# A change to a kernel

A Trainium2 kernel in Tile. Each change is traced through the code before it is run; then its result is given, and at the end why.

## The inputs

From the reference program:

~~~python
D_MODEL = 1024
BATCH = 1
SEQ = 1024
DEPTH = 2
N_MIXERS = 2
GDN_HEADS = 8
GDN_HEAD_DIM = 128
GDN_DIM = GDN_HEADS * GDN_HEAD_DIM
GDN_CONV = 4
GDN_CHUNK = 64
S5_DIM = D_MODEL
S5_GROUP = 16
S5_GROUPS = S5_DIM // S5_GROUP
S5_STATE = 64
S5_CHUNK = 128
XA_HEADS = 4
XA_HEAD_DIM = 128
XA_DIM = XA_HEADS * XA_HEAD_DIM
MEM_LEN = 256
D_FF = 4 * D_MODEL
MIX_DIM = GDN_DIM + XA_DIM
GDN_IN = 4 * GDN_DIM + 2 * GDN_HEADS + XA_DIM
S5_IN = S5_DIM + XA_DIM
DN_ALPHA = (2 * DEPTH) ** 0.25
DN_BETA = (8 * DEPTH) ** -0.25
LN_EPS = 1e-5
RMS_EPS = 1e-6
N_GDN_LAYERS = (DEPTH + N_MIXERS - 1) // N_MIXERS
N_S5_LAYERS = DEPTH // N_MIXERS
kernel_name = "hybrid_gdn_s5_memxattn_deepnorm"
~~~

The reference program's inputs, by name, type and shape:

~~~text
x: float32 [1, 1024, 1024]
mem: float32 [1, 256, 1024]
w_kv_mem: float32 [2, 1024, 1024]
w_o: float32 [2, 1536, 1024]
ln1_g: float32 [2, 1024]
ln1_b: float32 [2, 1024]
ln2_g: float32 [2, 1024]
ln2_b: float32 [2, 1024]
mlp_w1: float32 [2, 1024, 4096]
mlp_w2: float32 [2, 4096, 1024]
gdn_w_in: float32 [1, 1024, 4624]
gdn_conv_w: float32 [1, 4, 3072]
gdn_a_log: float32 [1, 8]
gdn_dt_bias: float32 [1, 8]
gdn_norm_g: float32 [1, 128]
s5_w_in: float32 [1, 1024, 1536]
s5_a_re: float32 [1, 64, 64]
s5_a_im: float32 [1, 64, 64]
s5_b_re: float32 [1, 64, 64, 16]
s5_b_im: float32 [1, 64, 64, 16]
s5_c_re: float32 [1, 64, 16, 64]
s5_c_im: float32 [1, 64, 16, 64]
s5_log_dt: float32 [1, 64]
s5_d: float32 [1, 1024]
s5_w_glu: float32 [1, 1024, 1024]
s5_b_glu: float32 [1, 1024]
~~~

## The kernel

This version passes the check below. Parts that the changes do not touch are left out, as marked.

~~~python
import math
from contextlib import ExitStack
import numpy as np
import concourse.bass as bass
import concourse.tile as tile
from concourse import mybir
from concourse.masks import make_identity
F32 = mybir.dt.float32
F32R = mybir.dt.float32r
AF = mybir.ActivationFunctionType
ALU = mybir.AluOpType
AX = mybir.AxisListType
P = 128
T = 1024
D = 1024
KT = D // P
HALF = 512
# ... lines 18 to 20 left out
def f32(ap):
    return ap.bitcast(F32)
class Trunk:
# ... lines 24 to 33 left out
        self.ps = ctx.enter_context(tc.tile_pool(name="ps", bufs=1, space=bass.MemoryType.PSUM))
# ... lines 35 to 46 left out
    def settle(self, first, last, reach=0.0, ahead=15.0, passes=1, margin=0.0, late=0.0, hold=1e3, stay=(0.0, 0.0), turn_=0.0):
        E = mybir.EngineType
# ... lines 49 to 53 left out
        before = set().union(*[uses(i) for i in traced[:k0]])
# ... lines 55 to 92 left out
        for x, i in enumerate(ins):
            new, big, shared = [], 1, i.engine in (E.DVE, E.Pool)
# ... lines 95 to 138 left out
        after, then = [[] for _ in ins], [[] for _ in ins]
# ... lines 140 to 144 left out
        held, next_ = {}, [[] for _ in ins]
# ... lines 146 to 156 left out
        sets = [{AF.Exp: 0, AF.Tanh: 0, AF.Sin: 1, AF.Gelu_apprx_tanh: 2, AF.Sigmoid: 3}.get(i.func) if i.opcode == "Activation" else None for i in ins]
# ... lines 158 to 161 left out
        for _ in range(passes):
# ... lines 163 to 178 left out
            for t in turn:
                held = sum(1 for nm in users if self.home[nm][:2] == t and nm in before)
# ... lines 181 to 183 left out
            def room(x):
# ... lines 185 to 193 left out
            ready, wait = [0.0] * n, [len(d | f) for d, f in zip(deps, follow)]
# ... lines 195 to 269 left out
    def price(self, i, big):
        E = mybir.EngineType
# ... lines 272 to 283 left out
        if i.engine == E.PE:
# ... lines 285 to 289 left out
            part = i.outs[0].bass_ap.ap[0][1] / P
# ... lines 291 to 296 left out
        if i.engine == E.Activation:
            bank = self.home.get(i.ins[0].bass_ap.tensor.name, "s")[0] == "ps"
# ... lines 299 to 315 left out
    def tile(self, tag, shape, dt=F32, nm="t"):
        self.uid += 1
        t = self.sp.tile(shape, dt, tag=tag, name=f"{nm}_{self.uid}", bufs=self.TAGS[tag])
        self.home[t.tensor.name] = "sp", tag, self.TAGS[tag]
        return t
    def psum(self, tag="mm", nm="ps", shape=(P, HALF)):
        self.uid += 1
        t = self.ps.tile(list(shape), F32, tag=tag, name=f"{nm}_{self.uid}", bufs=self.BANKS[tag])
        self.home[t.tensor.name] = "ps", tag, self.BANKS[tag]
        return t
    def load_raw(self, src, nm="raw"):
        r = self.tile("raw", [P, 1024], F32, nm)
        self.nc.sync.dma_start(r, src)
        return r
    def load_split(self, src, tag, nm):
        nc = self.nc
        r = self.load_raw(src, nm + "r")
        hi = self.tile(tag, [P, 1024], F32R, nm + "h")
        lo = self.tile(tag, [P, 1024], F32R, nm + "l")
        nc.scalar.copy(hi, r)
        nc.vector.tensor_tensor(lo, r, f32(hi), op=ALU.subtract)
        return hi, lo
    def load_split2(self, src, tag, nm):
        nc = self.nc
        r = self.load_raw(src, nm + "r")
        out = []
        for c in range(2):
            hi = self.tile(tag, [P, HALF], F32R, nm + "h")
            lo = self.tile(tag, [P, HALF], F32R, nm + "l")
            s = r[:, c * HALF:(c + 1) * HALF]
            nc.scalar.copy(hi, s)
            nc.vector.tensor_tensor(lo, s, f32(hi), op=ALU.subtract)
            out.append((hi, lo))
        return out
    def mm3(self, ps, a, b, start, stop, onto=False):
        mm = self.nc.tensor.matmul
        mm(ps, a[0], b[0], start=start, stop=False, skip_group_check=onto)
        mm(ps, a[0], b[1], start=False, stop=False, skip_group_check=onto)
        mm(ps, a[1], b[0], start=False, stop=stop, skip_group_check=onto)
    def new_xT(self):
        return [self.new_half(h) for h in range(2)]
    def new_half(self, h):
        return tuple(self.tile("xT", [P, KT, HALF], F32R, f"xT{p}{h}") for p in "hl")
    def proj_half(self, w, xT, h, nm, banks=("mm",)):
        self.proj += 1
        ps = self.psum(banks[self.proj % len(banks)], nm)
        for k in range(KT):
            t, c = (w[k // 4], k % 4) if isinstance(w, list) else (w, k)
            c = slice(c * P, (c + 1) * P)
            self.mm3(ps, (t[0][:, c], t[1][:, c]), (xT[h][0][:, k, :], xT[h][1][:, k, :]), k == 0, k == KT - 1)
        return ps
    def proj_fm(self, src, xT, evac, nm, banks=("mm",)):
# ... lines 368 to 412 left out
        t = self.tile("xT", [P, 4, 1024], dt, nm)
# ... lines 414 to 465 left out
        ps = self.psum("pa", "xt", (P, 4, P))
# ... lines 467 to 472 left out
        for hi, lo in outs:
# ... lines 474 to 479 left out
        hi, lo = xT[tau // 4]
# ... lines 481 to 489 left out
            t = [self.tile("w1", [P, 2, HALF], F32R, "xB") for _ in range(4)]
            return [t[0:2], t[2:4]]
        t = self.tile("xT", [P, 2, 4, HALF], F32R, "xB")
# ... lines 493 to 503 left out
        hi = self.tile(tag, [P, HALF], F32R, nm + "h")
        lo = self.tile(tag, [P, HALF], F32R, nm + "l")
        nc.scalar.copy(hi, s)
        nc.vector.tensor_tensor(lo, s, f32(hi), op=ALU.subtract)
# ... lines 508 to 510 left out
        o = self.tile("h4", [P, HALF], F32, "hid") if self.home[x.tensor.name][0] == "ps" else x
# ... lines 512 to 523 left out
            A11 = self.tile("h4", [P, HALF], F32, "hid")
# ... lines 525 to 533 left out
        p1 = self.tile("h3", [P, HALF], F32, "p1")
# ... lines 535 to 548 left out
    def mlp_weights(self, i, n, more):
# ... lines 550 to 560 left out
        A21, A22 = (self.tile("h4", [P, HALF], F32, "w1r") for _ in range(2))
        for c, o in enumerate((A21, A22)):
            self.nc.sync.dma_start(o, self.a["w1"][i, 2 * n + 1][:, c * HALF:(c + 1) * HALF])
        new = lambda nm: self.tile("h3", [P, HALF], F32, nm)
# ... lines 565 to 572 left out
        O = {}
# ... lines 574 to 581 left out
    def mlp_pair(self, n, O, B, ahead, held):
        nc = self.nc
        V = nc.vector
        new = lambda nm: self.tile("h3", [P, HALF], F32, nm)
        X = {1: "11", 2: "21", 3: "22", 4: "n4", 5: "t1", 6: "t2", 7: "t3"}
        go = lambda m, ps, start: self.block(ps, O[m], B[X[m]], start)
# ... lines 588 to 656 left out
    def mlp_first(self, i, B, ahead, side):
        held = []
        self.layer = i
        O = self.mlp_weights(i, 0, not ahead)
        for n in range(16):
            nxt = self.mlp_weights(i, n + 1, n + 1 >= 4) if n < 15 else None
            self.mlp_pair(n, O, B, ahead, held)
            O = nxt
# ... lines 665 to 668 left out
        self.sets = [("mm", "mm", "pi", "po"), ("pa", "pa", "pa", "sc")]
# ... lines 670 to 678 left out
    def mlp_round(self, i, r, pairs, xd, acc, side):
# ... lines 680 to 684 left out
        r1, r2, t2 = self.quad(F32, "wr"), [], []
        for j, n in enumerate(pairs):
            if j == 4:
                r1.append(self.tile("raw", [P, 1024], F32, "wr"))
            w2(n, 0, r1[j])
        def source(m, j, n):
# ... lines 691 to 693 left out
                r2.append(self.tile("w1" if j < 4 else "raw", [P, 1024], F32, "wr"))
                w2(n, 1, r2[j])
            if m == 6:
                sub(r1[j][:, L], r1[j][:, R], r1[j][:, L])
                t2.append(acc["t2"][:, j] if j < 4 else self.tile("h4", [P, HALF], F32, "t2"))
# ... lines 699 to 706 left out
        left = {1: 0, 2: 1, 3: 6, 4: 2, 5: 3, 6: 4, 7: 5}
        into = {1: 0, 6: 1, 2: 0, 7: 3, 5: 3, 4: 2, 3: 1}
        held, fresh = {}, {0, 1, 2, 3}
        if "t2" not in acc:
            acc["t2"] = self.tile("xT", [P, 4, HALF], F32, "t2")
        for at, m in enumerate((1, 2, 6, 5, 7, 3, 4)):
            own, onto = at % 2, m in (6, 7, 4, 3)
            if not onto:
                held[own] = [self.psum(t, f"q{m}") for t in self.sets[own]]
            bank = held[own]
            for j, n in enumerate(pairs):
                s = self.tile("h3", [P, HALF], F32, "hr")
# ... lines 719 to 731 left out
                    x = self.tile("h4", [P, HALF], F32, "xr")
# ... lines 733 to 738 left out
    def operand(self, s, nm):
        nc = self.nc
        hi = self.tile("h2", [P, HALF], F32R, nm + "h")
        lo = self.tile("h1", [P, HALF], F32R, nm + "l")
        nc.scalar.copy(hi, s)
        nc.vector.tensor_tensor(lo, s, f32(hi), op=ALU.subtract)
        return hi, lo
# ... lines 746 to 750 left out
            r = self.tile("raw", [P, 1024], F32, "hr")
# ... lines 752 to 756 left out
                    both = self.tile("w1", [P, 2, HALF], F32R, "hk")
                    hi, lo = both[:, 0], both[:, 1]
                else:
                    hi, lo = (self.tile(("h3", "h4")[x], [P, HALF], F32R, "hk") for x in range(2))
# ... lines 761 to 785 left out
        early = self.tile("h1", [P, 3 * P], F32, "early")
# ... lines 787 to 798 left out
        self.bd = self.tile("h4", [P, 8, 64], F32, "bd")
        self.iv = self.tile("h4", [P, HALF], F32, "iv")
        self.zi = self.tile("h4", [P, 8, 64], F32, "zi")
# ... lines 802 to 814 left out
    def load_xT(self, wba, wt, part):
        nc = self.nc
        rows = self.x_rows
        raw = [t[:, n, :] for t in rows for n in range(4)]
        wr = self.tile("raw", [P, 1024], F32, "wir")
# ... lines 820 to 825 left out
        first = {0: slice(0, 256), 1: slice(256, 512), 3: slice(512, 1024)}
# ... lines 827 to 838 left out
        xT = self.new_xT()
        w0 = [self.tile("w1", [P, 1024], F32R, "wi" + "hl"[n]) for n in range(2)]
# ... lines 841 to 873 left out
    def gdn_load_x(self):
        nc = self.nc
        wba = self.tile("h1", [P, KT * 16], F32, "wba")
        wt = self.tile("h1", [P, KT, 2, 16], F32R, "wbah")
        ba = self.tile("h1", [P, 8, 16], F32, "ba")
        pt = self.psum("pa", "bat", (P, 8, 32))
        pss = [self.psum(("po", "sc")[h], "ba") for h in range(2)]
        def part(h, xT, k):
            ps = pss[h]
            nc.tensor.matmul(ps[:32, :], wt[:, k].rearrange("p s c -> p (s c)"), xT[h][0][:, k, :], start=k == 0, stop=False)
            nc.tensor.matmul(ps[:16, :], wt[:, k, 0, :], xT[h][1][:, k, :], start=False, stop=k == KT - 1)
        xT, w0 = self.load_xT(wba, wt, part)
# ... lines 886 to 890 left out
            bt = self.tile("h1", [P, HALF], F32, "baT")
# ... lines 892 to 902 left out
    def gates(self, ba):
        nc = self.nc
        G = lambda n: self.small.pop().rearrange("p (t h) -> p t h", t=8)
# ... lines 906 to 917 left out
        tmp = self.tile("h1", [P, 4, 8, 8], F32, "tmp")
# ... lines 919 to 946 left out
        gs = self.tile("h1", [P, P], F32, "gcT")
        gr = self.tile("h1", [P, 2, 8, 4], F32, "gcr")
# ... lines 949 to 963 left out
    def conv_silu(self, m, xT, outs, tag, w=None):
# ... lines 965 to 967 left out
        def evac(h, ps):
            b = h * HALF
            nc.scalar.copy(cv[:, 3 + b:3 + b + HALF], ps)
            o = outs[h]
            w = self.cw[:, m, :]
            nc.scalar.activation(o, ps, AF.Copy, scale=w[:, 3:4])
            for j in range(3):
                nc.vector.scalar_tensor_tensor(o, cv[:, b + j:b + j + HALF], w[:, j:j + 1], o, op0=ALU.mult, op1=ALU.add)
            th = self.tile(tag, [P, HALF], F32, "th")
            nc.scalar.activation(th, o, AF.Tanh, scale=0.5)
            nc.vector.scalar_tensor_tensor(o, th, 1.0, o, op0=ALU.add, op1=ALU.mult)
# ... lines 979 to 991 left out
    def gdn_keys(self, h, xT, w=None):
# ... lines 993 to 1013 left out
        kd = self.tile("h1", [P, 4, P], F32, "kd")
# ... lines 1015 to 1021 left out
        n = self.tile("h1", [P, 4, P], F32, "NT")
# ... lines 1023 to 1037 left out
    def gdn_inverse_(self, h0):
        nc = self.nc
        V, G = nc.vector, nc.gpsimd
        X = self.tile("h5", [P, HALF], F32, "X1")
        Y = self.tile("h5", [P, HALF], F32, "X2")
# ... lines 1043 to 1064 left out
        T21 = Y[:, 64:128].rearrange("p (i c) -> p i c", i=8)
        V.tensor_tensor(wv, bc(T8[:, 1], 2), bc(Z, 1), op=ALU.mult)
        V.tensor_reduce(T21, wv, axis=AX.X, op=ALU.add)
# ... lines 1068 to 1109 left out
    def gdn_invert_tiles(self, h):
# ... lines 1111 to 1114 left out
        bank = lambda: self.psum("pi", "iv", (P, 8, 64))
        mm = lambda *a: nc.tensor.matmul(*a, start=True, stop=True)
        flat = lambda x: x.rearrange("p t c -> p (t c)")
        copy = (nc.scalar.copy, V.tensor_copy)
        nm = self.tile("h4", [P, HALF], F32, "nm")
# ... lines 1120 to 1123 left out
        for hf in range(2):
# ... lines 1125 to 1132 left out
        ps = bank()
# ... lines 1134 to 1142 left out
        ps, pt = bank(), self.psum("pa", "iv", (P, 8, 64))
# ... lines 1144 to 1148 left out
        TT = self.TT[h] = [self.tile("h3", [P, 4, P], F32, "iv") for _ in range(2)]
        V.tensor_copy(v0, ps[:, 0:4])
        for hf in range(2):
# ... lines 1152 to 1155 left out
        ps, pt = bank(), self.psum("pa", "iv", (P, 8, 64))
# ... lines 1157 to 1159 left out
        x = self.tile("h4", [P, 8, 64], F32, "x2")
# ... lines 1161 to 1163 left out
        ps = bank()
        for t in range(8):
            mm(ps[q[t % 2], t // 2], x[q[1], t], TT[t // 4][q[1], t % 4, q[1]])
        for hf in range(2):
# ... lines 1168 to 1182 left out
        d = self.tile("h2", [P, 4, P], F32, "Dq")
# ... lines 1184 to 1203 left out
    def gdn_gate(self, h, xT):
        nc = self.nc
        self.zs[h] = []
        def evac(hf, ps):
            th = self.tile("h2", [P, HALF], F32, "thz")
            nc.scalar.activation(th, ps, AF.Tanh, scale=0.5)
            zc = self.tile("h2", [P, HALF], F32, "zc")
            nc.scalar.copy(zc, ps)
            nc.vector.scalar_tensor_tensor(th, th, 1.0, zc, op0=ALU.add, op1=ALU.mult)
            self.zs[h].append(th)
        return self.proj_steps(self.a["w_in"][24 + h], xT, evac, "wz")
    def gdn_projections(self, h, xT):
# ... lines 1216 to 1221 left out
        self.qT[h] = [self.tile("h2", [P, HALF], F32, "qT") for _ in range(2)]
        self.qe[h] = []
        queries = self.conv_silu(h, xT, self.qT[h], "h2")
        for hf in range(2):
# ... lines 1226 to 1231 left out
        self.vT[h] = [self.tile("h2", [P, HALF], F32, "vT") for _ in range(2)]
        values = self.conv_silu(16 + h, xT, self.vT[h], "h2")
        gate = self.gdn_gate(h, xT)
        for hf in range(2):
# ... lines 1236 to 1242 left out
        for hf in range(2 * more):
# ... lines 1244 to 1246 left out
    def gdn_fill(self, h, xT, wait=0.0):
# ... lines 1248 to 1261 left out
    def gdn_recur(self, h):
# ... lines 1263 to 1267 left out
            kd = [self.tile("h3", [P, 4, P], F32, "kdl") for _ in range(2)]
# ... lines 1269 to 1271 left out
        for hf in range(2):
            nc.sync.dma_start(kd[hf], self.kdd[h, hf])
        S = None
        for hf in range(2):
            po = self.psum("po", "po", (P, 4, P))
            for t in range(4):
# ... lines 1278 to 1281 left out
                else:
# ... lines 1283 to 1286 left out
                    nc.tensor.matmul(po[:, t, :], qe[hf][:, t * P:(t + 1) * P], S, start=True, stop=False)
                    yield
                pe = self.psum("sc", "pe", (P, P))
# ... lines 1290 to 1292 left out
                yield
                if tt < 7:
                    pS = self.psum("sc", "pS", (P, P))
# ... lines 1296 to 1301 left out
                nc.tensor.matmul(po[:, t, :], at[:, tt, :], e, start=S is None, stop=True)
# ... lines 1303 to 1305 left out
                if t < 3:
                    yield
            so = self.sso[:, 4 * hf:4 * hf + 4, h]
            on = self.tile("h3", [P, 4, P], F32, "on")
            nc.scalar.copy(on, po)
# ... lines 1311 to 1317 left out
            yield
    def gdn_out_last(self):
        nc = self.nc
        while self.outs:
            h, hf, on = self.outs.pop()
            pt = self.psum("pi", "ot", (P, 4, P))
            for t in range(4):
                nc.tensor.transpose(pt[:, t, :], on[:, t, :], self.ident)
            oT = self.tile("h3", [P, 8, 64], F32, "oT")
            nc.vector.scalar_tensor_tensor(oT.rearrange("p s n -> p n s"), pt.rearrange("p t (n s) -> p (t n) s", s=8), self.ng,
                                           self.zs[h][hf].rearrange("p (n s) -> p n s", s=8), op0=ALU.mult, op1=ALU.mult)
            nc.sync.dma_start(self.cat[h * P:(h + 1) * P].rearrange("d (s n) -> d s n", s=8)[:, :, 64 * hf:64 * hf + 64], oT)
    def mem_kv(self, i, kv, front):
        nc = self.nc
        mh, ml = [], []
        for c in range(2):
            r = self.load_raw(self.a["memT"][:, c * 1024:(c + 1) * 1024], "mem")
            for q in range(2):
# ... lines 1336 to 1339 left out
                else:
                    hi = self.tile("h5" if front else "h2", [P, 2, 256], F32R, "memh")
                    lo = self.tile("h5" if front else "h2", [P, 2, 256], F32R, "meml")
                nc.scalar.copy(hi.rearrange("p k m -> p (k m)"), s)
                nc.vector.tensor_tensor(lo.rearrange("p k m -> p (k m)"), s, f32(hi.rearrange("p k m -> p (k m)")), op=ALU.subtract)
                mh.append(hi)
                ml.append(lo)
        q4 = self.quad(F32R, "kv")
        kh, kl = (x.rearrange("p (h m) -> p h m", h=4) for x in q4[0:2])
        vh, vl = (x.rearrange("p (m d) -> p m d", m=2) for x in q4[2:4])
        kv.extend((kh, kl, vh, vl))
        for h in range(4):
            two = not front and h % 2 == 0
            w = self.load_split2(self.a["wk"][i, h], "h3", "wk") if two else [self.load_split(self.a["wk"][i, h], "w1", "wk")]
            ps = self.psum("mm", "mk")
            for k in range(KT):
                v, c = (w[k // 4], k % 4) if two else (w[0], k)
                c = slice(c * P, (c + 1) * P)
                self.mm3(ps[:, :256], (v[0][:, c], v[1][:, c]), (mh[k // 2][:, k % 2, :], ml[k // 2][:, k % 2, :]), k == 0, k == KT - 1)
            nc.scalar.copy(kh[:, h, :], ps[:, :256])
            nc.vector.tensor_tensor(kl[:, h, :], ps[:, :256], f32(kh[:, h, :]), op=ALU.subtract)
            yield
        pv = [self.psum(b, "mv") for b in (("pi", "sc") if front else ("po", "sc"))]
        for c in range(4):
            w = self.load_split(self.a["wv"][i, c], "w1", "wv")
            for m in range(2):
                for j in range(2):
                    k = 2 * c + j
                    s, t = slice(j * HALF, (j + 1) * HALF), slice(m * P, (m + 1) * P)
                    self.mm3(pv[m], (mh[c][:, j, t], ml[c][:, j, t]), (w[0][:, s], w[1][:, s]), k == 0, k == KT - 1)
            if c == 3:
                for m in range(2):
                    nc.scalar.copy(vh[:, m, :], pv[m])
                    nc.vector.tensor_tensor(vl[:, m, :], pv[m], f32(vh[:, m, :]), op=ALU.subtract)
            yield
    def attend_q(self, src, xT, tags):
        nc = self.nc
        w = self.load_split(src, "w1", "wq")
        for hf in range(2):
            ps = self.proj_half(w, xT, hf, "wq")
# ... lines 1380 to 1386 left out
            nc.vector.tensor_tensor(lo, ps, f32(hi), op=ALU.subtract)
            yield hi, lo
    def attend_s(self, q, kv, h, tags, banks):
        nc = self.nc
        kh, kl = kv[:2]
        scale = P ** -0.5
        pp = []
        for c in range(2):
            ps = self.psum(banks[c], "sc", (P, 2, 256))
            for j in range(2):
                t = slice((2 * c + j) * P, (2 * c + j + 1) * P)
                self.mm3(ps[:, j, :], (q[0][:, t], q[1][:, t]), (kh[:, h, :], kl[:, h, :]), True, True)
            mx = self.tile("st", [P, 6], F32, "mx")
            nc.vector.tensor_reduce(mx[:, 0:2], ps, axis=AX.X, op=ALU.max)
            nc.vector.tensor_scalar(mx[:, 0:2], mx[:, 0:2], -scale, None, op0=ALU.mult)
            p = self.tile(tags[2], [P, 2, 256], F32, "p")
            for j in range(2):
                nc.scalar.activation(p[:, j, :], ps[:, j, :], AF.Exp, bias=mx[:, j:j + 1], scale=scale, accum_out=mx[:, 2 + j:3 + j])
            nc.vector.reciprocal(mx[:, 4:6], mx[:, 2:4])
            for j in range(2):
# ... lines 1407 to 1417 stand in the diff
            lo = self.tile(tags[4], [P, HALF], F32R, "pTl")
            nc.scalar.copy(hi, ps)
            nc.vector.tensor_tensor(lo, ps, f32(hi), op=ALU.subtract)
            pt.append((hi, lo))
        return pt
    def attend_v(self, pt, kv, h, hf, permute):
        vh, vl = kv[2:]
        ps = self.psum("mm", "pv")
        d = slice(h * P, (h + 1) * P)
        for m in range(2):
            self.mm3(ps, (vh[:, m, d], vl[:, m, d]), pt[m], m == 0, m == 1)
        self.keep_rows(8 + h, hf, ps, permute)
    def keep_rows(self, k, hf, ps, permute):
        nc = self.nc
        o = self.tile("h3", [P, 8, 64], F32, "ct")
        rows = self.cat[k * P:(k + 1) * P]
        if permute:
            nc.scalar.copy(o.rearrange("p s n -> p n s"), ps.rearrange("p (n s) -> p n s", s=8))
            nc.sync.dma_start(rows.rearrange("d (s n) -> d s n", s=8)[:, :, 64 * hf:64 * hf + 64], o)
        else:
            of = o.rearrange("p s n -> p (s n)")
            nc.scalar.copy(of, ps)
            nc.sync.dma_start(rows[:, hf * HALF:(hf + 1) * HALF], of)
    def out_proj(self, i, y, done, early):
        nc = self.nc
        tags = iter(["h2"] * 9 + ["h3"] * 7 + ["h4"] * 2)
        wk, hk = [], [[], [], []]
        def part(src, hi, lo, tag):
            r = self.tile(tag, [P, HALF], F32, "or")
            nc.sync.dma_start(r, src)
            nc.scalar.copy(hi, r)
            nc.vector.tensor_tensor(lo, r, f32(hi), op=ALU.subtract)
        def weights(j):
            wk.append([])
            for c in range(2):
                wk[j].append([self.tile(next(tags), [P, HALF], F32R, "ow") for _ in range(2)])
                part(self.a["w_o"][i, 5 + j][:, c * HALF:(c + 1) * HALF], *wk[j][c], "h3")
        def row(j, h, hi, lo, tag):
            hk[j].append((hi, lo))
            part(self.cat[(5 + j) * P:(6 + j) * P, h * HALF:(h + 1) * HALF], hi, lo, tag)
        for took in self.out_seven(i, y, early):
            if took == "early":
                ch = self.tile("xT", [P, 6, HALF], F32R, "oc")
                weights(0)
                for j in range(2):
                    row(j, 0, ch[:, 2 * j], ch[:, 2 * j + 1], "h3")
            elif took == "late":
                weights(1)
                weights(2)
                row(2, 0, ch[:, 4], ch[:, 5], "h3")
            else:
                yield took
        for j in range(3):
            row(j, 1, *[self.tile(next(tags), [P, HALF], F32R, "oc") for _ in range(2)], "raw")
        for tau in range(8):
            yield from self.acc_steps(tau, hk, wk, self.adder(y[tau]), ("pi", "po", "sc"))
            done(tau)
    def out_seven(self, i, y, early):
        nc = self.nc
        V = nc.vector
        tt = lambda o, x, z, op: V.tensor_tensor(o, x, z, op=op)
        A_, S_ = ALU.add, ALU.subtract
        pairs = (8, 9), (10, 11), (0, 1), (2, 3)
        sets = [("mm", "mm", "pa", "pa")] * 2 if early else [("mm", "mm", "pi", "po"), ("pa", "pa", "pa", "sc")]
        w = self.a["w_o"][i]
        row = lambda k: self.cat[k * P:(k + 1) * P]
        L, R = slice(0, HALF), slice(HALF, 2 * HALF)
# ... lines 1485 to 1487 left out
                o.append(self.tile("xT", [P, 8, HALF], F32, "os"))
# ... lines 1489 to 1493 left out
        def sources(m, j):
            if j == 4:
                out = []
                for src, c in ((row(4), m in (4, 8)), (w[4], m in (3, 8))):
                    out.append(self.tile("h3", [P, HALF], F32, "o4"))
                    nc.sync.dma_start(out[-1], src[:, (L, R)[c]])
                return out
            aL, bL, aR, bR, rL, qL, rR, qR = (x[h][:, 4 * p + j] for x in (ab, rq) for h in range(2) for p in range(2))
            if m == 6:
                if j % 2 == 0:
                    spare.append([self.tile("w1", [P, 2, HALF], F32, "os") for _ in range(2)])
                s1, t2 = (x[:, j % 2] for x in spare[j // 2])
                tt(s1, aR, bR, A_)
                tt(rL, rR, rL, S_)
                tt(aR, aL, aR, S_)
                tt(t2, qR, rL, S_)
                tt(aL, s1, aL, S_)
            elif spare:
                s1, t2 = (x[:, j % 2] for x in spare[j // 2])
            if m == 7:
                tt(rR, qR, rR, S_)
                tt(bL, bL, aL, S_)
            if m == 4:
                tt(t2, qL, t2, S_)
            return {1: lambda: (aL, rL), 2: lambda: (bL, qL), 6: lambda: (aL, t2), 5: lambda: (s1, rL), 7: lambda: (aR, rR),
                    3: lambda: (bL, qR), 4: lambda: (bR, t2)}[m]()
        def operand(s, tag, nm):
            if isinstance(tag, str):
                t = self.tile(tag, [P, 2, HALF], F32R, nm)
                hi, lo = t[:, 0], t[:, 1]
            else:
                hi, lo = (self.tile(t, [P, HALF], F32R, nm) for t in tag)
            nc.scalar.copy(hi, s)
            tt(lo, s, f32(hi), S_)
            return hi, lo
        chain = {1: 0, 6: 0, 7: 0, 4: 0, 2: 1, 5: 1, 3: 1, 8: 0, 0: 1}
        into = {1: 0, 6: 1, 2: 0, 7: 3, 5: 3, 4: 2, 3: 1, 8: 3, 0: 0}
        held, fresh = {}, {0, 1, 2, 3}
        for m in (2, 1, 6, 7, 4, 5, 3, 8, 0):
            onto = m in (6, 7, 4, 3)
            if not onto:
                held[chain[m]] = [self.psum(t, f"o{m}") for t in sets[chain[m]]]
            bank = held[chain[m]]
            items = {0: (4,), 8: (4,), 3: range(5), 4: range(5)}.get(m, range(4))
            for j in items:
                left, right = sources(m, j)
# ... lines 1540 to 1564 left out
        self.yd = d("yd", [8, 8, P, P])
# ... lines 1566 to 1585 left out
    def s5_compact(self):
        nc = self.nc
        V, G = nc.vector, nc.gpsimd
        a = self.a
        sg = self.const("sg", [P, 1])
        G.memset(sg, 1.0)
        G.memset(sg[0:64], -1.0)
        self.sg = sg
# ... lines 1594 to 1599 left out
        tt = lambda o, x, y, op: V.tensor_tensor(o, x, y, op=op)
        M, A_, S_ = ALU.mult, ALU.add, ALU.subtract
# ... lines 1602 to 1637 left out
    def s5_phases(self):
# ... lines 1639 to 1641 left out
        M, A_, S_ = ALU.mult, ALU.add, ALU.subtract
# ... lines 1643 to 1650 left out
        room = self.tile("h5", [P, HALF], F32, "ph")
# ... lines 1652 to 1688 left out
    def combine(self, x, y, pr, pi, b, nm, tag="h5"):
# ... lines 1690 to 1692 left out
        gs = slice(4 * b, 4 * b + 4)
        xb, yb = (z[:, gs, :].unsqueeze(2).to_broadcast([P, 4, n, 16]) for z in (x, y))
        pr, pi = (z.rearrange("p d g -> p g d").unsqueeze(3).to_broadcast([P, 4, n, 16]) for z in (pr, pi))
        eng.tensor_tensor(o, xb, pr, op=ALU.mult)
        eng.tensor_tensor(w, yb, pi, op=ALU.mult)
        eng.tensor_tensor(o, o, w, op=ALU.add)
        return o
    def s5_coeffs(self, m):
        nc = self.nc
        V = nc.vector
        M, A_, S_ = ALU.mult, ALU.add, ALU.subtract
        tt = lambda o, x, y, op: V.tensor_tensor(o, x, y, op=op)
# ... lines 1705 to 1716 left out
        tt(co[:, 0], co[:, 0], x[:, 2], A_)
        tt(co[:, 1], x[:, 1], fr, M)
        tt(x[:, 2], x[:, 0], fi, M)
        tt(co[:, 1], co[:, 1], x[:, 2], S_)
        yield co
    def s5_mats(self, m, co, banks):
# ... lines 1723 to 1725 left out
        gl = [slice(4 * b, 4 * b + 4) for b in range(2)]
        h1 = []
        for b in range(2):
            h1.append(self.combine(co[:, 2], co[:, 3], re[:, 0:8, gl[b]], im[:, 0:8, gl[b]], b, "H1"))
            nc.gpsimd.dma_start(self.h1d[m, :, gl[b], 0:8], h1[b])
        dd = [self.dd(2 * m + b) for b in range(2)]
        pz = self.psum(banks[0], "pz", (P, 2, P))
        both = co.rearrange("p f g i -> p (f g i)")
        for b in range(2):
            for g in range(4):
                c = 16 * (4 * b + g)
                nc.tensor.matmul(pz[32 * g:32 * g + 32, b], both[:, c:c + 32], flat(h1[b][:, g]), start=True, stop=True)
# ... lines 1738 to 1743 left out
        for b in range(2):
# ... lines 1745 to 1747 left out
            pg = self.psum(banks[2 * b + 1], "pg", (P, 4, P))
# ... lines 1749 to 1753 left out
    def s5_u(self, m, xT):
        nc = self.nc
        u = self.s5t[:, T:2 * T] if m == 1 else self.s5t[:, 0:T]
        def evac(hf, ps):
            nc.scalar.copy(u.rearrange("p (s n) -> p s n", s=8)[:, 4 - 4 * hf:8 - 4 * hf], ps.rearrange("p (s n) -> p s n", s=4)[:, ::-1, :])
        w = self.load_split(self.a["w_in5"][m], "w1", "wu")
        evac(0, self.proj_half(w, xT, 0, "wu"))
        yield
        evac(1, self.proj_half(w, xT, 1, "wu"))
        nc.sync.dma_start(self.ud[m].rearrange("s c n -> c s n"), u.rearrange("p (s n) -> p s n", s=8))
        yield
# ... lines 1765 to 1768 left out
    def s5_driving(self, m):
        out = []
        for b in range(2):
            gs = slice(4 * b, 4 * b + 4)
            G1 = self.s5_load("G1", "h1", self.g1d[m, :, gs])
            c, q = (2 * m + b) % 8, m // 4
            tabs = []
            for x in range(2):
                t = self.tile("h2", [P, 4, P], F32, "tab")
# ... lines 1778 to 1782 left out
    def s5_reading(self, m):
        M0 = self.last_local if m == 7 else self.s5_local(m, self.s5t[:, T:2 * T])
        H = [self.s5_load("H1", "h2" if m == 7 else "h1", self.h1d[m, :, 4 * b:4 * b + 4, 1:9, :].rearrange("p g d o -> p g (d o)")) for b in range(2)]
# ... lines 1786 to 1791 left out
    def s5_drive(self, m, loads):
        nc = self.nc
        V = nc.vector
        M, A_ = ALU.mult, ALU.add
# ... lines 1796 to 1798 left out
        for b, (G1, tab) in enumerate(loads):
            g0 = 8 * m + 4 * b
            def swap(o, x):
                nc.scalar.copy(o[0:64], x[64:128])
                nc.scalar.copy(o[64:128], x[0:64])
            p1 = self.psum("pa", "p1", (P, 4, P))
            for g in range(4):
                nc.tensor.matmul(p1[:, g, :], G1[:, g], u[:, 4 * b + g, :], start=True, stop=True)
            r = self.tile("h1", [P, 4, P], F32, "r")
            t1 = self.tile("h3", [P, 4, P], F32, "t1")
            t2 = self.tile("h3", [P, 4, P], F32, "t2")
            swap(r, p1)
            V.tensor_tensor(t1, p1, tab[0], op=M)
            V.tensor_tensor(t2, r, tab[1], op=M)
            V.tensor_tensor(t1, t1, t2, op=A_)
            for g in range(4):
                V.tensor_tensor_scan(t2[:, g, :], self.r8[:, g0 + g:g0 + g + 1].to_broadcast([P, P]), t1[:, g, :], 0.0, M, A_)
            V.tensor_tensor(t1, t2, tab[1], op=M)
            V.tensor_tensor(r, t2, tab[0], op=M)
            swap(t2, t1)
            V.tensor_tensor(r, r, t2, op=A_)
            rs.append(r)
        return u, rs
    def s5_read(self, m, u, rs, M0, H):
        nc = self.nc
        for b, r in enumerate(rs):
            H1 = H[b]
            py = self.psum(("po", "pa")[b], "py", (P, 4, P))
            for g in range(4):
                nc.tensor.matmul(py[:, g, :], M0[:, 4 * b + g, :], u[:, 4 * b + g, :], start=True, stop=False)
                nc.tensor.matmul(py[:, g, 1:], H1[:, g], r[:, g, 0:P - 1], start=False, stop=True)
            zg = self.tile("h3", [P, 4, P], F32, "zg")
            nc.scalar.activation(zg, py, AF.Gelu_apprx_tanh)
            nc.sync.dma_start(self.yd[m].rearrange("s (o g) n -> (s o) g n", o=16)[:, 4 * b:4 * b + 4, :], zg)
    def dd(self, n):
        o = self.tile("S", [P, 16], F32, "dd")
        self.nc.vector.tensor_scalar(o, self.quads, self.dsk[:, n:n + 1], None, op0=ALU.mult)
# ... lines 1836 to 1885 stand in the diff
        def queries(h, hf):
            if hf == 0:
                q[h] = self.attend_q(self.a["w_in"][32 + h], xT, tags), []
            q[h][1].append(next(q[h][0]))
        def scores(h, hf):
            return self.attend_s(q[h][1][hf], kv, h, tags, banks[hf])
        queries(0, 0)
        queries(0, 1)
        p = [scores(0, 0)]
        for h in range(4):
# ... lines 1896 to 1901 left out
            ta = self.attend_t(p[0], tags)
# ... lines 1903 to 1906 left out
            tb = self.attend_t(p[1], tags)
            self.attend_v(ta, kv, h, 0, True)
            if h < 3:
                p = [scores(h + 1, 0)]
            else:
                self.take(last, 3.3)
# ... lines 1913 to 1919 stand in the diff
        banks = ("pi", "sc")
        kv = []
        mem = self.mem_kv(1, kv, True)
        def K(n):
            for _ in range(n):
                next(mem)
        def U(m, hf):
            if hf == 0:
                self.us[m % 2] = self.s5_u(m, xT)
            next(self.us[m % 2])
        def Q(h, hf):
            if hf == 0:
# ... lines 1932 to 1940 stand in the diff
            if m == 0:
                loads[0] = self.s5_driving(0)
            r[m] = self.s5_drive(m, loads.pop(m))
            if m < 7:
                loads[m + 1] = self.s5_driving(m + 1)
            r[m] += self.s5_reading(m)
        def read(m):
            self.s5_read(m, *r.pop(m))
        g = self.glu()
        G = lambda: next(g, None)
        self.last_local = self.s5_local(7, self.tile("scr", [P, 10 * P], F32, "ml")[:, :8 * P])
# ... lines 1952 to 1957 stand in the diff
        d = lambda n, shape: self.dp.tile(shape, F32, tag=n, name=n)
        self.dsk = self.const("dsk", [P, 16])
        self.quads = self.const("quads", [P, 16])
        self.busy_start()
        self.gdn_consts()
        self.s5_scratch()
        self.wsum = d("wsum", [2, 4, 2, P, T])
        self.cat = d("cat0", [1536, T])
        xT, w0 = self.gdn_load_x()
        self.kTs = self.quad(F32, "kT")
        self.TT, self.qT, self.qe, self.vT, self.zs, self.outs = {}, {}, {}, {}, {}, []
        for h in range(2):
            for _ in self.gdn_keys(h, xT, (w0, None)[h]):
                pass
# ... lines 1972 to 1974 left out
        kv = []
        for _ in self.mem_kv(0, kv, False):
            pass
        tags = ("h4", "h3", "h2", "h2", "h2")
        fill = self.gdn_fill(0, xT, 30.0)
        self.memory_heads(xT, kv, tags, fill)
# ... lines 1981 to 1990 left out
        y = self.rows(x)
# ... lines 1992 to 1999 left out
        for _ in steps:
            pass
        self.cat = d("cat1", [1536, T])
        def u_front(xT):
            self.s5t = self.tile("xT", [P, 4 * T], F32, "s5t")
            self.us = [self.s5_u(m, xT) for m in range(2)]
            for u in self.us:
                next(u)
                yield
        xT = self.mlp_block(0, B, ahead, self.x1, self.s5_side, self.x2, u_front)
# ... lines 2010 to 2012 left out
        y = self.rows(self.x2)
        steps, B, ahead = self.block_end(1, y, self.x3)
        for _ in steps:
            pass
        self.mlp_block(1, B, ahead, self.x3, None, a["out"].rearrange("(n s) d -> s n d", s=8), None)
        self.settle(self.begin, self.nc.cur_bb.bb.instructions[-1], reach=40.0, ahead=1e9, margin=0.2, late=0.7, stay=(0.7, 4.0), turn_=0.04)
    def busy_start(self):
        nc = self.nc
        self.x_rows = [self.tile("xT", [P, 4, 1024], F32, "x") for _ in range(2)]
        ones = [self.x_rows[0][:, 1, :P], self.tile("h2", [P, P], F32, "ws")]
        for o in ones:
            nc.vector.memset(o, 1.0)
        ps = self.psum("mm", "ws", (P, P))
# ... lines 2026 to 2028 left out
    def rows(self, src):
        tags = iter(["h1"] * 7 + ["h5"] * 5 + ["h4"] * 4)
        y = [[self.tile(next(tags), [P, HALF], F32, "y") for c in range(2)] for tau in range(8)]
        for tau in range(8):
            for c in range(2):
                self.nc.sync.dma_start(y[tau][c], src[tau][:, c * HALF:(c + 1) * HALF])
        return y
    def block_end(self, i, y, xd):
        V = self.nc.vector
        B, ahead = {}, []
        def done(tau):
            if tau == 0:
                self.gb1 = self.load_gb(self.a["ln1_g"][i:i + 1], self.a["ln1_b"][i:i + 1])
            if tau in (0, 4):
                for m in (("11", "21"), ("22", "t1", "t2", "t3"))[tau // 4]:
# ... lines 2044 to 2051 left out
            pa, pc = (self.flipped(x) for x in y[tau])
            if tau < 4:
                for m, x, o in (("11", pa, y[tau][0]), ("21", pc, y[tau][1])):
# ... lines 2055 to 2060 left out
            t1, t2 = (as4(w[:, n * HALF:(n + 1) * HALF]) for n in range(2))
            V.tensor_tensor(t1, pa, a, op=ALU.subtract)
            fill("t1", t1)
            V.tensor_tensor(t2, pc, t1, op=ALU.subtract)
            fill("t2", t2)
            fill("22", pc)
            V.tensor_tensor(a, t2, a, op=ALU.subtract)
            fill("t3", a)
            V.tensor_tensor(c, c, t2, op=ALU.subtract)
            if tau == 7:
                self.mlp_ahead(i, 3, B, ahead)
                B["n4"] = self.x_parts("w1")
# ... lines 2073 to 2075 left out
    def mlp_block(self, i, B, ahead, xd, side, out, more):
        new = []
        def done(y, tau):
            if tau == 0:
                self.gb2 = self.load_gb(self.a["ln2_g"][i:i + 1], self.a["ln2_b"][i:i + 1])
                if more:
                    new.extend(self.new_xT())
# ... lines 2083 to 2091 left out
            if more and tau == 7:
                self.last_x(y, new, more(new))
            elif more and tau < 6:
                self.transpose_x(y[tau], tau, new)
        self.mlp_first(i, B, ahead, side)
        self.mlp_second(i, xd, done, side)
        return new
    def s5_side(self, fb, banks=None):
# ... lines 2100 to 2104 left out
        elif fb <= 4:
# ... lines 2106 to 2110 left out
        if 5 <= fb <= 12:
            co = next(self.coeffs.pop(fb - 5))
            self.s5_mats(fb - 5, co, banks)
def tiles(w):
    n = w.shape[1] // 128
    return np.ascontiguousarray(w.reshape(8, 128, n, 128).transpose(2, 1, 0, 3).reshape(n, 128, 1024))
def layouts(x):
# ... lines 2118 to 2121 left out
    o["memT"] = c(x["mem"][0].T.reshape(8, 128, 256).transpose(1, 0, 2).reshape(128, 2048))
    o["wk"] = np.stack([tiles(x["w_kv_mem"][i][:, :512]) for i in range(2)])
    o["wv"] = c(x["w_kv_mem"][:, :, 512:].reshape(2, 4, 2, 128, 512).transpose(0, 1, 3, 2, 4).reshape(2, 4, 128, 1024))
    for n in ("ln1_g", "ln1_b", "ln2_g", "ln2_b"):
        o[n] = c(x[n])
    o["w1"] = np.stack([tiles(x["mlp_w1"][i]) for i in range(2)])
    o["w2"] = c(x["mlp_w2"].reshape(2, 32, 128, 1024))
    w = x["gdn_w_in"][0]
    o["w_in"] = tiles(np.concatenate([w[:, :4096], w[:, 4112:]], 1))
    o["wba"] = c(w[:, 4096:4112].reshape(8, 128, 16).transpose(1, 0, 2).reshape(128, 128))
    o["cw"] = c(x["gdn_conv_w"][0].reshape(4, 24, 128).transpose(2, 1, 0))
    o["al"] = c(x["gdn_a_log"].reshape(1, 8))
    o["dtb"] = c(x["gdn_dt_bias"].reshape(1, 8))
    o["ng"] = c(x["gdn_norm_g"].reshape(128, 1))
    swap = np.arange(1024).reshape(8, 8, 16).transpose(0, 2, 1).reshape(1024)
    w = x["s5_w_in"][0]
    o["w_in5"] = tiles(np.concatenate([w[:, :1024][:, swap], w[:, 1024:]], 1))
# ... lines 2139 to 2141 left out
    o["ldt"] = c(x["s5_log_dt"].reshape(1, 64))
    halves = lambda a: c(np.concatenate([a[:, :32], a[:, 32:]], 0))
    o["aim_t"] = halves(aim)
    o["ldt_t"] = c(x["s5_log_dt"].reshape(2, 32))
    b = [x[f"s5_b_{r}"][0].transpose(1, 0, 2) for r in ("re", "im")]
    o["b1"], o["b2"] = c(np.concatenate(b, 0)), c(np.concatenate(b[::-1], 0))
    d = [x[f"s5_c_{r}"][0].transpose(2, 0, 1) for r in ("re", "im")]
    o["c1"], o["c2"] = c(np.concatenate(d, 0)), c(np.concatenate(d[::-1], 0))
# ... lines 2150 to 2156 stand in the diff
    return o
_OUT = [T, D]
def kernel(**inputs):
    import concourse.bacc as _bacc
    from concourse.bass_utils import run_bass_kernel_spmd as _run
    nc = _bacc.Bacc("TRN2", target_bir_lowering=False, num_devices=1)
# ... lines 2163 to 2171 left out
    return r.results[0]["out_0_dram"].reshape(1, T, D)
~~~

## The check

Each version is built for the chip and then run in the instruction-level simulator with its race detector on. The run must end, and the outputs must be finite and agree with the reference within bounds. A version can fail by a data race, a semaphore race, a deadlock, NaN or inf, wrong values, a read of memory that it has not written, or a refusal by the build. The simulator fills memory that was never written with NaN and refuses most reads of bytes that still belong to an earlier tile. Tile gives a tile its slot at its first write; tiles of one tag take their slots in the order in which the code first writes them, while other ready work may be reordered; a deadlock over slots is found when the kernel is built.

## Change 1, to the kernel above

~~~diff
--- before.py
+++ after.py
@@ -1407,11 +1407,11 @@
                 nc.vector.tensor_scalar(p[:, j, :], p[:, j, :], mx[:, 4 + j:5 + j], None, op0=ALU.mult)
             pp.append(p)
         return pp
-    def attend_t(self, pp, tags):
+    def attend_t(self, pp, tags, banks=("po", "sc")):
         nc = self.nc
         pt = []
         for m in range(2):
-            ps = self.psum(("po", "sc")[m], "pT")
+            ps = self.psum(banks[m], "pT")
             for t in range(4):
                 nc.tensor.transpose(ps[:, t * P:(t + 1) * P], pp[t // 2][:, t % 2, m * P:(m + 1) * P], self.ident)
             hi = self.tile(tags[3], [P, HALF], F32R, "pTh")
@@ -1836,50 +1836,108 @@
         return o
     def glu(self):
         nc = self.nc
+        tt = nc.vector.tensor_tensor
+        A_, S_ = ALU.add, ALU.subtract
         bg = self.const("bglu", [P, 8])
         nc.sync.dma_start(bg, self.a["bglu"])
-        ws = [self.load_split(self.a["w_glu"][m], "w1", "wg") for m in range(2)]
-        zT = self.new_xT()
-        def rows(h, ks):
-            for k in ks:
-                r = self.tile("h2", [P, 4, P], F32, "zg")
-                nc.sync.dma_start(r, self.yd[k].rearrange("s c n -> c s n")[:, 4 * h:4 * h + 4])
-                r = r.rearrange("p s n -> p (s n)")
-                nc.scalar.copy(zT[h][0][:, k, :], r)
-                nc.vector.tensor_tensor(zT[h][1][:, k, :], r, f32(zT[h][0][:, k, :]), op=ALU.subtract)
-        for h in range(2):
-            rows(h, range(KT - 2))
-        for k in range(KT - 2, KT):
+        w, z, room = [], [], []
+        def load(t, rows, get):
+            for k in rows:
+                get(t[:, k], k)
+        def weights(c):
+            return lambda o, k: nc.sync.dma_start(o, self.a["w_glu"][k][:, c * HALF:(c + 1) * HALF])
+        def gated(h):
+            return lambda o, k: nc.sync.dma_start(o.rearrange("p (s n) -> p s n", s=4), self.yd[k].rearrange("s c n -> c s n")[:, 4 * h:4 * h + 4])
+        new = lambda nm: self.tile("xT", [P, KT, HALF], F32, nm)
+        w.append(new("gw"))
+        z.append(new("gz"))
+        for k in range(4):
+            load(w[0], (k,), weights(1))
+            load(z[0], (k,), gated(0))
+        yield
+        w.append(new("gw"))
+        z.append(new("gz"))
+        for k in range(4):
+            load(w[1], (k, 4 + k), weights(0))
+            load(z[1], (k,), gated(1))
+        for k in (4, 5, 6, 7):
             for h in range(2):
-                rows(h, (k,))
-        yield
-        def evac(m, hf, ps):
-            sg = self.tile("h3", [P, HALF], F32, "sig")
-            nc.scalar.activation(sg, ps, AF.Sigmoid, bias=bg[:, m:m + 1])
-            z = self.tile("h4", [P, HALF], F32, "zz")
-            nc.vector.tensor_tensor(z, f32(zT[hf][0][:, m, :]), f32(zT[hf][1][:, m, :]), op=ALU.add)
-            nc.vector.tensor_tensor(sg, sg, z, op=ALU.mult)
-            nc.sync.dma_start(self.cat[m * P:(m + 1) * P, hf * HALF:(hf + 1) * HALF], sg)
-        def part(w, ps, hf, ks):
-            for k in ks:
-                c = slice(k * P, (k + 1) * P)
-                self.mm3(ps, (w[0][:, c], w[1][:, c]), (zT[hf][0][:, k, :], zT[hf][1][:, k, :]), k == 0, k == KT - 1)
-        first = [(m, hf) for hf in range(2) for m in range(2)]
-        pss = []
-        for n, (m, hf) in enumerate(first):
-            pss.append(self.psum(("pa", "pa", "pa", "pi")[n], "wg"))
-            part(ws[m], pss[-1], hf, range(KT - 2))
-            if n < 2:
+                load(z[h], (k,), gated(h))
+            load(w[0], (k,), weights(1))
+            if k in (5, 7):
                 yield
-        for (m, hf), ps in sorted(zip(first, pss), key=lambda x: x[0]):
-            part(ws[m], ps, hf, range(KT - 2, KT))
-            evac(m, hf, ps)
-        yield
-        for m in range(2, 8):
-            w = (self.load_split2(self.a["w_glu"][m], "h2", "wg") if m == 2 else self.load_split(self.a["w_glu"][m], "w1", "wg"))
-            for h in range(2):
-                evac(m, h, self.proj_half(w, zT, h, "wg"))
-            yield
+        def sources(m, j):
+            aL, aR, bL, bR = (w[c][:, 4 * p + j] for p in range(2) for c in range(2))
+            rL, rR, qL, qR = (z[c][:, 4 * p + j] for p in range(2) for c in range(2))
+            if m == 5:
+                if j % 2 == 0:
+                    room.append([self.tile("w1", [P, 2, HALF], F32, "gs") for _ in range(2)])
+                s, t2 = (x[:, j % 2] for x in room[j // 2])
+                tt(s, aR, bR, op=A_)
+                tt(rL, rR, rL, op=S_)
+            elif room:
+                s, t2 = (x[:, j % 2] for x in room[j // 2])
+            if m == 6:
+                tt(t2, qR, rL, op=S_)
+                tt(aR, aL, aR, op=S_)
+                tt(aL, s, aL, op=S_)
+            if m == 3:
+                tt(s, bL, aL, op=S_)
+            if m == 7:
+                tt(rL, qR, rR, op=S_)
+            if m == 4:
+                tt(t2, qL, t2, op=S_)
+            return {1: lambda: (aL, rL), 5: lambda: (s, rL), 6: lambda: (aL, t2), 3: lambda: (s, qR),
+                    7: lambda: (aR, rL), 4: lambda: (bR, t2), 2: lambda: (bL, qL)}[m]()
+        def operand(s, tag, nm):
+            if isinstance(tag, str):
+                t = self.tile(tag, [P, 2, HALF], F32R, nm)
+                hi, lo = t[:, 0], t[:, 1]
+            else:
+                hi, lo = (self.tile(t, [P, HALF], F32R, nm) for t in tag)
+            nc.scalar.copy(hi, s)
+            tt(lo, s, f32(hi), op=S_)
+            return hi, lo
+        keep = {0: ["h2"] * 4, 1: ["h1"] * 3 + ["h4"], 3: ["h1"] * 4}
+        o = {}
+        def gate(q, t, x):
+            m, h = t + 4 * (q < 2), q % 2
+            if q == 2:
+                o[q, t] = self.tile("h3", [P, HALF], F32, "sig")
+                y = self.tile("h3", [P, HALF], F32, "zz")
+                gated(0)(y, t)
+            else:
+                y = z[h][:, m]
+            nc.scalar.activation(o[q, t], x, AF.Sigmoid, bias=bg[:, m:m + 1])
+            tt(o[q, t], o[q, t], y, op=ALU.mult)
+            nc.sync.dma_start(self.cat[m * P:(m + 1) * P, h * HALF:(h + 1) * HALF], o[q, t])
+        sets = ("pa", "pa", "pa", "sc"), ("mm", "mm", "pi", "po")
+        held = {}
+        for m in (1, 5, 6, 3, 7, 4, 2):
+            own, onto = int(m in (5, 3, 2)), m in (6, 7, 4, 3)
+            if not onto:
+                held[own] = [self.psum(t, f"g{m}") for t in sets[own]]
+            bank = held[own]
+            for j in range(4):
+                left, right = sources(m, j)
+                a = operand(left, "raw", "gk")
+                b = operand(right, ("h2", "h2"), "gx")
+                for t in range(4):
+                    c = slice(t * P, (t + 1) * P)
+                    self.mm3(bank[t], (a[0][:, c], a[1][:, c]), b, j == 0 and not onto, j == 3, onto)
+                    if j < 3:
+                        continue
+                    if m in (1, 5, 6):
+                        q = {1: 0, 5: 3, 6: 1}[m]
+                        o[q, t] = self.tile(keep[q][t], [P, HALF], F32, "go")
+                        nc.scalar.copy(o[q, t], bank[t])
+                    elif m == 4:
+                        gate(2, t, bank[t])
+                    else:
+                        q = {3: 1, 7: 3, 2: 0}[m]
+                        tt(o[q, t], bank[t], o[q, t], op=A_)
+                        gate(q, t, o[q, t])
+                yield
     def memory_heads(self, xT, kv, tags, last):
         q = {}
         banks = ("pi", "pa"), ("pa", "pa")
@@ -1913,7 +1971,7 @@
             self.attend_v(tb, kv, h, 1, True)
             if h < 3:
                 p.append(scores(h + 1, 1))
-    FRONT = "K K D0 K K U20 U21 R0 D1 K K U30 U31 R1 D2 K K Q00 U40 U41 R2 D3 Q01 S00 U50 U51 R3 D4 T00 V00 S01 Q10 U60 U61 R4 D5 Q11 T01 V01 S10 U70 U71 R5 D6 T10 V10 Q20 S11 Q30 R6 D7 Q21 Q31 T11 V11 S20 R7 S21 T20 G V20 G T21 V21 S30 S31 G T30 T31 V30 V31 G G G G G G G"
+    FRONT = "K K D0 K K U20 U21 R0 D1 K K U30 U31 R1 D2 K K Q00 U40 U41 R2 D3 Q01 S00 U50 U51 R3 D4 T00 V00 S01 Q10 U60 U61 R4 D5 Q11 T01 V01 S10 U70 U71 R5 D6 T10 V10 Q20 S11 Q30 R6 D7 Q21 G Q31 G T11 V11 S20 R7 G S21 G T20 V20 G T21 V21 S30 G S31 T30 G T31 V30 V31 G G G G G G G G G G G G G G G G G G G G G G G G"
     def s5_front(self, xT):
         tags = ("h4", "h4", "h5", "h4", "h5")
         q, p, t, r, loads = {}, {}, {}, {}, {}
@@ -1932,9 +1990,9 @@
                 q[h] = self.attend_q(self.a["w_in5"][8 + h], xT, ("gb",) if h == 3 else tags), []
             q[h][1].append(next(q[h][0]))
         def S(h, hf):
-            p[hf] = self.attend_s(q[h][1][hf], kv, h, tags, ("mm", "mm") if h == 3 and hf else banks)
+            p[hf] = self.attend_s(q[h][1][hf], kv, h, tags, ("pi", "mm") if h == 3 or h == 2 and hf else banks)
         def T(h, hf):
-            t[hf] = self.attend_t(p[hf], tags)
+            t[hf] = self.attend_t(p[hf], tags, ("po", "mm") if h > 1 else ("po", "sc"))
         def V(h, hf):
             self.attend_v(t[hf], kv, h, hf, False)
         def drive(m):
@@ -1952,6 +2010,8 @@
         todo = {"K": lambda: K(1), "D": drive, "R": read, "Q": Q, "S": S, "T": T, "V": V, "U": U, "G": G}
         for step in self.FRONT.split():
             todo[step[0]](*[int(c) for c in step[1:]])
+        for _ in g:
+            pass
     def run(self):
         nc = self.nc
         a = self.a
@@ -2150,7 +2210,7 @@
     o["dskT"] = np.zeros((4, 32, 16), np.float32)
     o["dskT"][:, :16] = x["s5_d"].reshape(16, 4, 16).transpose(1, 2, 0)
     o["dskT"] = o["dskT"].reshape(128, 16)
-    o["w_glu"] = tiles(x["s5_w_glu"][0][swap][:, swap])
+    o["w_glu"] = c(x["s5_w_glu"][0][swap][:, swap].reshape(8, 128, 1024))
     o["bglu"] = c(x["s5_b_glu"][0][swap].reshape(8, 128).T)
     w = x["w_o"]
     o["w_o"] = c(np.stack([w[0], np.concatenate([w[1][:1024][swap], w[1][1024:]])]).reshape(2, 12, 128, 1024))
~~~

### Trace

1. Hunks in order.
 - `attend_t` gains `banks=("po", "sc")` and uses `self.psum(banks[m], "pT")`.
 - `glu` is rewritten as a seven-product scheme. It uses four `xT` tiles (`w[0..1]`, `z[0..1]`), four `w1` tiles (`room`), operands in `raw` and `h2`, kept results in `h2`/`h1`/`h4`, and gate tiles in `h3`. Its banks are `pa,pa,pa,sc` and `mm,mm,pi,po`.
 - `FRONT` spreads more `G` steps.
 - `S` and `T` change banks for heads 2 and 3.
 - A drain loop over `g` is added.
 - `w_glu` is laid out by rows instead of by `tiles`.

2. `attend_t`: the `memory_heads` calls `self.attend_t(p[0], tags)` get the default, which is the old pair. This closes.

3. Host layout. The shape is still [8, 128, 1024], and `w_glu[k]` now holds rows 128k..128k+127 with all columns. `weights(c)` takes columns 512c..512c+511, so each [128, 512] source matches `t[:, k]`. `w[0]` gets `weights(1)` (output blocks 4-7) and `w[1]` gets `weights(0)` (blocks 0-3). `lhsT = a[0][:, c]` is then W[k rows, block t], as `tiles` gave before. This closes.

4. Coverage of the loads.
 - First step: `w[0]` rows 0-3, `z[0]` rows 0-3.
 - Second step: `load(w[1], (k, 4 + k), ...)` for k 0..3 gives all 8 rows; `z[1]` gets 0-3. Then k=4,5 fill both `z` and `w[0]`, and it yields at k=5.
 - Third step: k=6,7, yield.
 All 32 slices are written. Is `yd` written first? In `FRONT` the first two `G`s follow R6 and read `yd[0..5]`. The third follows R7 and reads `yd[6]`, `yd[7]`. This closes.

5. Algebra. The unpacking order is (p0,c0),(p0,c1),(p1,c0),(p1,c1), giving A11=aL, A21=aR, A12=bL, A22=bR and B11=rL, B12=rR, B21=qL, B22=qR.
 - m=1: aL·rL is P1. Bank set 0, copied to `o[0,t]`.
 - m=5: s=aR+bR (S1), rL=rR-rL (T1). P5 in set 1, copied to `o[3,t]`.
 - m=6: t2=qR-T1 (T2), aR=aL-aR (S3, uses the old aL), aL=S1-aL (S2). Set 0 now holds P1+P6, copied to `o[1,t]`.
 - m=3: s=bL-S2 (S4), times qR. Set 1 holds P5+P3; added to `o[1]` it gives P1+P6+P5+P3 = C12.
 - m=7: rL=qR-rR (T3), times S3. Set 0 holds P1+P6+P7; with `o[3]`=P5 it is C22.
 - m=4: t2=qL-T2, times bR. Set 0 becomes P1+P6+P7+A22(B21-T2) = C21.
 - m=2: fresh set 1, bL·qL, plus P1 gives C12's neighbour C11.
 Each in-place source is overwritten only after its last reader. T1 is last read in m=6 before m=7 replaces it, and S1 is last read in m=6 before m=3. This closes.

6. Is `s` undefined when m=1? `room` is empty, neither branch runs, and only the lambda `(aL, rL)` is called. For m=5, j=0 and j=2 append; j=1 uses `room[0]` and j=3 uses `room[1]`. This closes.

7. Gate indices: `m, h = t + 4 * (q < 2), q % 2`. q=0 writes blocks 4-7 half 0, q=1 blocks 4-7 half 1, q=2 blocks 0-3 half 0, q=3 blocks 0-3 half 1. Each `cat` block is written once. The multiplier `z[h][:, m]` is qL for q=0, qR for q=1 and rR for q=3, none of which `tt` ever writes. For q=2 it would be rL, which is clobbered, but that branch reloads from `yd[t]`. `bg[:, m:m+1]` follows the same m. This closes.

8. Accumulation flags. `start` is `j == 0 and not onto`, so m=1, 5, 2 open with start at j=0 over a full 512-column bank. 6, 7, 4, 3 continue with start false and `skip_group_check`. By the Trainium skill's PSUM page, a matmul without `first_mm` adds where the bit is set. No other group shares these banks while held, so the sums survive. The reads between products (copy at m=1, then m=6 writes) go through tile dependencies. Legal for engines: `tt(o, bank, o)` has one PSUM input.

9. Bank occupancy. `out_seven` holds `mm,mm,pi,po` with `pa,pa,pa,sc`, so these eight fit. Set 0 is taken at the fourth `G`, after S21. Do later front steps need `pa` or `sc`? T20/T21/T30/T31 use `("po","mm")`; S30/S31 use `("pi","mm")`; V uses `mm`. R7 (`po`,`pa`) and S20 (`pi`,`sc`) come before. The fourth to seventh `G` (the last after T30) finish m=1. The eighth, after V31, starts m=5 and takes `mm,mm,pi,po`, which no attention step needs any more. m=2 takes set 1 again after the m=3 reads. No cycle.

10. `xT` slots. The first `G` now stands before Q31, so `w[0]` and `z[0]` need slots while xT half 1 is still needed. Half 0 is read by U70, Q20 and Q30, all before that `G`, so its two tiles (hi, lo) are free. `w[1]`, `z[1]` come in the second `G`, after Q31, the last reader of half 1. `s5t` and the `kv` tile stay, as before, and the total remains the same. The hidden TAGS and `settle` lines are not judged.

11. Other tags.
 - `h2`: 4 kept plus 2-4 operands; `out_proj` keeps 9 at once.
 - `h1`: 4 (q=3) + 3 (q=1) = 7; `rows` keeps 7 at once. The printed S5 users of `h1` are done by R7.
 - `h4`: one, after all attention steps.
 - `w1`: four [P,2,HALF], 4096 bytes each, the slot size of [P,1024]; the old `ws` held four, and the Q loads are over.
 - `raw`: one 4096-byte operand at a time.
 - `h3`: in `gate(2)`, `y` is written first, then `sig`; both end with that t.
 Each fits.

12. Order of T/V/S among themselves: S21, T20, V20, T21, V21, S30, S31, T30, T31, V30, V31, the same sequence as before, so `p`/`t` entries are not overwritten early. The 31 yields are covered by the `G`s and the drain, so every `cat` block is traced before the output projection.

13. Operand types: `hi`/`lo` are F32R written by scalar copy and vector subtract, as in `mm3`'s other users. The loaded F32 tiles never enter a matmul directly. Precision: the same split scheme with one level of recombination, as in `out_seven`; fp32 sums add only small rounding.

14. Correction to step 5: the m=2 line should read simply that P1+P2 gives C11. Nothing else changes.

15. Weighing: no fault follows from the printed lines. The riskiest access is the early `w[0]`/`z[0]` allocation before Q31, closed by Q30 being the last reader of half 0. Next is the clobbered rL in the q=2 gate, closed by `gated(0)(y, t)`. What remains open is the hidden slot counts and the `settle` scheduler. The forecast is a pass.

Verdict before the run: it passes the check (chance of passing: 85 in 100).

### Result

The version passed the check.

## Why change 1 passed

A near version produced NaN or inf:

~~~text
NonfiniteError: yd_124 has 65536 nan elements, 100%
~~~

From that version to this one:

~~~diff
--- before.py
+++ after.py
@@ -1865,5 +1865,6 @@
                 load(z[h], (k,), gated(h))
             load(w[0], (k,), weights(1))
-        yield
+            if k in (5, 7):
+                yield
         def sources(m, j):
             aL, aR, bL, bR = (w[c][:, 4 * p + j] for p in range(2) for c in range(2))
@@ -1971,5 +1972,5 @@
             if h < 3:
                 p.append(scores(h + 1, 1))
-    FRONT = "K K D0 K K U20 U21 R0 D1 K K U30 U31 R1 D2 K K Q00 U40 U41 R2 D3 Q01 S00 U50 U51 R3 D4 T00 V00 S01 Q10 U60 U61 R4 D5 Q11 T01 V01 S10 U70 U71 R5 D6 T10 V10 Q20 S11 Q30 R6 D7 Q21 G Q31 G T11 V11 S20 R7 S21 G T20 V20 G T21 V21 S30 G S31 T30 G T31 V30 V31 G G G G G G G G G G G G G G G G G G G G G G G G"
+    FRONT = "K K D0 K K U20 U21 R0 D1 K K U30 U31 R1 D2 K K Q00 U40 U41 R2 D3 Q01 S00 U50 U51 R3 D4 T00 V00 S01 Q10 U60 U61 R4 D5 Q11 T01 V01 S10 U70 U71 R5 D6 T10 V10 Q20 S11 Q30 R6 D7 Q21 G Q31 G T11 V11 S20 R7 G S21 G T20 V20 G T21 V21 S30 G S31 T30 G T31 V30 V31 G G G G G G G G G G G G G G G G G G G G G G G G"
     def s5_front(self, xT):
         tags = ("h4", "h4", "h5", "h4", "h5")
@@ -2010,4 +2011,6 @@
         for step in self.FRONT.split():
             todo[step[0]](*[int(c) for c in step[1:]])
+        for _ in g:
+            pass
     def run(self):
         nc = self.nc
~~~

The place most easily broken is `glu` reading `self.yd[k]` with `gated(h)` before `s5_read` has written it. R7 writes `yd[7]`, and the second `G` stands before R7. In the passing code `if k in (5, 7): yield` stops that step after rows 4 and 5. Rows 6 and 7 come with the third `G`, which `FRONT` now places directly after R7.

In the near version the only `yield` followed the whole loop over (4, 5, 6, 7). The second `G`, before `T11 V11 S20 R7`, therefore also issued the loads of `yd[7]`. Tile orders a read behind writes already traced, and R7's write had not been traced, so nothing held the read back. Unwritten memory is NaN in the simulator. One gated load takes 128 channels × 4 × 128 = 65536 elements, which matches "65536 nan elements, 100%" on `yd_124`. That this is a half of `yd[7]` is likely, as the message gives no index. Row 6 was already safe after R6.

The deciding rule comes from the code's trace order together with the check's NaN fill. On a chip the same early load would take stale DRAM (not run).

The trace in hindsight. The forecast was right. Step 4 decided it: the first two `G`s read at most `yd[0..5]`, and "The third follows R7 and reads `yd[6]`, `yd[7]`". Recounted: 1 + 2 + 7 × 4 = 31 yields; m=1 takes the fourth to seventh `G`, and m=5 starts with the eighth, after V31. Step 15 ranked the `xT` slots as riskiest, while the near run shows the `yd[7]` order was the fragile one. Steps 9, 10 and 11 rested on left-out slot and bank counts. The pass settles those for the build, and `settle` for this simulated run.

To carry over. When a generator's DRAM loads are interleaved with their producers by a step string, match each yield to its step and check that every row read has been written by a step traced earlier.
